# A change to a kernel

A Trainium2 kernel in raw Bass. Each change is traced through the code before it is run; then its result is given, and at the end why.

## The inputs

From the reference program:

~~~python
D_MODEL = 1024
BATCH = 1
SEQ = 512
DEPTH = 2
GRID_W = 64
CTX_LEN = 256
EPS = 1e-6
ROPE_THETA = 10000.0
Q_BLOCK = 128
A_HEADS = 8
A_NOPE = 64
A_ROPE = 32
A_V = 64
A_QK = A_NOPE + A_ROPE
KV_LORA = 256
Q_LORA = 768
A_WIDTH = A_HEADS * A_V
B_HEADS = 4
B_DK = 64
B_DV = 128
B_KW = B_HEADS * B_DK
B_WIDTH = B_HEADS * B_DV
GATE_RANK = 16
GATE_TAU = 16.0
CHUNK = 64
C_HEADS = 16
C_HD = 64
C_WIDTH = C_HEADS * C_HD
WIN_ROWS = 8
WIN_COLS = 16
EVEN_SPLITS = (Q_LORA, KV_LORA, A_ROPE, A_WIDTH, B_KW, B_KW, B_WIDTH, 2 * GATE_RANK, B_WIDTH)
EVEN_IN = sum(EVEN_SPLITS)
ODD_IN = 4 * C_WIDTH
N_EVEN = (DEPTH + 1) // 2
N_ODD = DEPTH // 2
HEAD_DIM = 64
N_HEADS_MOBA = 8
N_HEADS_DIL = 8
N_HEADS_EVEN = N_HEADS_MOBA + N_HEADS_DIL
EVEN_WIDTH = N_HEADS_EVEN * HEAD_DIM
MOBA_BLOCK = 256
MOBA_TOPK = 3
MOBA_Q_CHUNK = 32
DIL_PAIRS = ((128, 1), (512, 4), (2048, 16))
N_HEADS_DIFF = 8
DIFF_HEAD_DIM = 64
DIFF_WIDTH = N_HEADS_DIFF * 2 * DIFF_HEAD_DIM
DIFF_Q_BLOCK = 128
def setup_inputs(seed=0):
    out = dict(first_inputs(seed))
    for name, value in second_inputs(seed + 1).items():
        if name != "x":
            out[name + "_2"] = value
    return out
def setup_inputs(seed=0):
    import zlib
    import numpy as np
    out = dict(_drawn_inputs(seed))
    spreads = {}
    factors = {'norm_g': 2.777,
     'ev_q_norm': 8.0,
     'ev_w_uq': 3.455,
     'ev_kv_norm': 8.0,
     'ev_q_gain': 8.0,
     'ev_k_gain': 8.0,
     'ev_gate_b': 6.049,
     'ev_gla_norm': 5.365,
     'od_q_gain': 8.0,
     'od_k_gain': 8.0,
     'od_rpb': 8.0,
     'even_norm_2': 7.739,
     'odd_lambda_q1_2': 7.984,
     'odd_lambda_k1_2': 5.828,
     'odd_lambda_k2_2': 5.196,
     'odd_subln_2': 3.956,
     'ffn_conv_b_2': 8.0,
     'ffn_norm_2': 3.674}
    for name, (base, spread) in spreads.items():
        noise = np.random.default_rng([zlib.crc32(name.encode()), seed]).standard_normal(out[name].shape)
        drawn = base * np.exp(spread * noise) if base else spread * noise
        out[name] = jnp.asarray(drawn.astype(out[name].dtype))
    for name, factor in factors.items():
        out[name] = (out[name] * factor).astype(out[name].dtype)
    return out
~~~

## The kernel

This version passes the check below. Parts that the changes do not touch are left out, as marked.

~~~python
import math
from contextlib import ExitStack
import numpy as np
import concourse.bass as bass
from concourse import mybir
F32 = mybir.dt.float32
ACT = mybir.ActivationFunctionType
ALU = mybir.AluOpType
AX = mybir.AxisListType
D, L, C = 1024, 512, 256
N = L + C
KC = D // 128
SLOTS, TILE = 8, 1024
D_FF = 2816
FC = D_FF // 128
EPS, DIFF_EPS = 1e-6, 1e-5
LAMBDA_INIT = 0.8 - 0.6 * math.exp(-0.3)
# ... lines 18 to 24 stand in the diff
FIRST_TILE = {}
_at = 0
for _name, _n in STREAM:
    FIRST_TILE[_name] = _at
    _at += _n
# ... lines 30 to 32 left out
for _name, _n in [("ada_b", 48), ("norm_g", 16), ("q_norm", 6), ("kv_norm", 2), ("q_gain", 1), ("k_gain", 1),
# ... lines 34 to 37 left out
NVEC = _at
# ... lines 39 to 45 left out
def program(nc, tokens, cond, weights, vec, con, gate_w, rpb, late, lam_in, out):
    ctx = ExitStack()
    with ctx:
        SB = ctx.enter_context(nc.sbuf_tensor("SB", [128, 53184], F32))
        PS = ctx.enter_context(nc.psum_tensor("PS", [128, 8, 512], F32))
        sems = {}
        def sem(name):
            if name not in sems:
                sems[name] = ctx.enter_context(nc.semaphore(name))
            return sems[name]
# ... lines 56 to 59 left out
        def view(at, chunks, width, parts=128):
            return SB[0:parts, at:at + chunks * width].rearrange("p (c n) -> p c n", c=chunks)
        X = view(area(KC * N), KC, N)
        h_at = area(KC * N)
        H = view(h_at, KC, N)
        H5 = view(h_at, KC, L)
        W = view(area(SLOTS * TILE), SLOTS, TILE)
        con_at = area(NCON)
        vec_at = area(NVEC)
        MOD = SB[:, area(96):top[0]].rearrange("p (c s) -> p c s", s=2)
        MG = SB[:, area(32):top[0]].rearrange("p (c s) -> p c s", s=2)
        STAT = SB[:, area(64):top[0]]
        COND = SB[:, area(16):top[0]]
        ONES = SB[:, area(128):top[0]]
        EPSV = SB[:, area(4):top[0]]
        BIG = top[0]
# ... lines 76 to 78 left out
        def vec_(name, i=0, parts=128):
            if isinstance(i, int):
                return SB[0:parts, vec_at + VEC[name] + i:vec_at + VEC[name] + i + 1]
            return SB[0:parts, bass.ds(i + (vec_at + VEC[name]), 1)]
        IDENT = con_("ident", 128)
        PROJ = view(BIG, EV_CHUNKS, N)
        TMP = BIG + EV_CHUNKS * N
        QH = view(h_at, 8, N, 96)
        KH = view(BIG + GQ * N, 8, N, 96)
        V1 = view(BIG, 6, 512)
        GLOG = view(h_at, 6, 512)
        GVT = view(h_at + 3072, 6, 512)
        KTM = view(TMP, 6, 256)
# ... lines 92 to 97 left out
        def tiles(name, n, body):
# ... lines 99 to 103 left out
            def turn(eng):
# ... lines 105 to 112 left out
                for t in range(head + SLOTS * full, n):
                    body(t // 8, t % 8, (g0 + t) // SLOTS, (g0 + t) % SLOTS)
# ... lines 115 to 124 left out
        for name, n, split in [("ev_in", EV_CHUNKS, "both"), ("uq", 8, "both"), ("ukv", 12, "both"), ("ev_out", 8, "dve"),
                               ("od_q", 8, "both"), ("od_kv", 16, "both"), ("od_z", 8, "both"), ("od_out", 8, "dve"),
                               ("e2_in", 24, "both"), ("e2_out", 8, "dve"), ("up0", 44, "dve"), ("down0", 8, "dve"),
                               ("df_in", 24, "both"), ("df_out", 8, "dve"), ("up1", 44, "dve"), ("down1", 8, "dve")]:
            plan(name, n, split)
        def evacuated(name):
            return ev_base[name][0], ev_base[name][1]
        NAMES = list(ev_base)
        def after(name):
            i = NAMES.index(name) + 1
            return evacuated(NAMES[i]) if i < len(NAMES) else tuple(ev_now)
        def wait_projected(eng, name):
            a, d = after(name)
            eng.wait_ge(sem("evac_act"), a)
            eng.wait_ge(sem("evac_dve"), d)
        def halves(n):
            return [(0, 0, L)] if n == L else [(0, 0, L), (1, L, N)]
        class Chain:
            def __init__(self, eng, name):
                self.eng, self.sem, self.n = eng, sem(name), 0
            def link(self, ins):
# ... lines 146 to 152 stand in the diff
            if d0:
                pe.wait_ge(sem("evac_dve"), d0)
            banks = 8 if ntok == L else 4
            def body(q, s, rnd, slot):
                pe.wait_ge(sem(f"w_ready{slot}"), (rnd + 1) * 16)
                if not (isinstance(q, int) and 8 * q + s < banks):
                    if split == "both":
                        cnt = q * 4 + ((s // 2 - 3) if banks == 8 else ((s - 4) // 2 + 1))
                        pe.wait_ge(sem("evac_dve" if s % 2 else "evac_act"), cnt + (d0 if s % 2 else a0))
# ... lines 162 to 173 stand in the diff
            return PS[0:m, 2 * (s % 4):2 * (s % 4) + 2, :].rearrange("p b n -> p (b n)")[:, 0:N]
        def evac_act(act, name, n, dst, ntok, m=128):
            g0 = FIRST_TILE[name]
            def body(q, s, rnd, slot):
                if s % 2 == 0:
                    act.wait_ge(sem("tile_used"), q * 8 + (g0 + s + 1))
                    act.activation(dst[:, q * 8 + s, 0:ntok], result(s, ntok, m), ACT.Copy)\
                       .then_inc(sem("evac_act"), 1)
            tiles(name, n, body)(act)
        def evac_dve(v, name, n, dst, ntok, m=128):
            g0 = FIRST_TILE[name]
            def body(q, s, rnd, slot):
                if s % 2:
                    v.wait_ge(sem("tile_used"), q * 8 + (g0 + s + 1))
                    v.tensor_copy(dst[:, q * 8 + s, 0:ntok], result(s, ntok, m)).then_inc(sem("evac_dve"), 1)
            tiles(name, n, body)(v)
        def residual_dve(v, name, ntok, gate):
            g0 = FIRST_TILE[name]
            for t in range(8):
                v.wait_ge(sem("tile_used"), g0 + t + 1)
                parts = halves(ntok)
                for b, lo, hi in parts:
                    r = result(t, ntok)[:, lo:hi]
                    if gate is None:
                        last = v.tensor_tensor(X[:, t, lo:hi], r, X[:, t, lo:hi], ALU.add)
                    else:
                        last = v.scalar_tensor_tensor(X[:, t, lo:hi], r, gate(t, b), X[:, t, lo:hi], ALU.mult, ALU.add)
                last.then_inc(sem("evac_dve"), 1)
        norm_no = {}
        def norm(name, chunks):
            if name not in norm_no:
                norm_no[name] = (len(norm_no), sum(c for _, c in norm_no.values()))
                norm_no[name] = (norm_no[name][0], chunks)
            names = list(norm_no)
            i = names.index(name)
            return i, sum(norm_no[x][1] for x in names[:i])
        for _n, _c in [("n_ev", 8), ("n_q", 6), ("n_kv", 2), ("n_od", 8), ("n_e2", 8), ("n_f0", 8),
                       ("n_df", 8), ("n_f1", 8), ("n_fin", 8)]:
# ... lines 212 to 219 stand in the diff
            act.wait_ge(sem("rs_log"), i + 1)
            act.activation(rs, rs, ACT.Exp, scale=-0.5).then_inc(sem("rs_ready"), 1)
        def norm_pe(pe, name, sq, chunks, ntok):
            i, c0 = norm(name, chunks)
            for c in range(chunks):
                pe.wait_ge(sem("squared"), c0 + c + 1)
                for b, lo, hi in halves(ntok):
                    last = pe.matmul(PS[:, b, 0:hi - lo], ONES, sq[:, c, lo:hi], start=(c == 0), stop=(c == chunks - 1))
            last.then_inc(sem("summed"), 1)
        def norm_dve(v, name, src, dst, chunks, ntok, rs, gain):
            i, c0 = norm(name, chunks)
            v.wait_ge(sem("rs_ready"), i + 1)
            for c in range(chunks):
                for b, lo, hi in (halves(ntok) if gain(c, 0) is not gain(c, 1) or ntok == L else [(0, 0, N)]):
                    last = v.scalar_tensor_tensor(dst[:, c, lo:hi], src[:, c, lo:hi], gain(c, b), rs[:, lo:hi],
                                                  ALU.mult, ALU.mult)
                last.then_inc(sem("normed"), 1)
        def wait_normed(eng, name):
            i, c0 = norm(name, 0)
            eng.wait_ge(sem("normed"), c0 + norm_no[name][1])
        def shift_act(act, name, layer):
            i, c0 = norm(name, 0)
            for c in range(KC):
                act.wait_ge(sem("normed"), c0 + c + 1)
                for b, lo, hi in halves(N):
                    last = act.activation(H[:, c, lo:hi], H[:, c, lo:hi], ACT.Identity,
                                          bias=MOD[:, 24 * layer + c, b:b + 1])
                last.then_inc(sem("shifted"), 1)
        class Heads:
            made = []
            normed = rotated = 0
            def __init__(self, src, chunks, ntok, parts=128, normalise=None, width=0, rope=None, tmp=0):
                self.src, self.chunks, self.ntok, self.parts = src, chunks, ntok, parts
                self.ones, self.gain = normalise if normalise else (None, None)
                self.width, self.rope = width, rope
                self.n0, self.r0 = Heads.normed, Heads.rotated
                if normalise:
                    Heads.normed += chunks
                if rope:
                    Heads.rotated += chunks
                self.SQ = view(tmp, 2, ntok, parts)
                self.RS = view(tmp + 2 * ntok, 2, ntok, parts)
                at = tmp + (4 * ntok if normalise else 0)
                self.T1 = view(at, 2, L, parts)
                self.T2 = view(at + 2 * L, 2, L, parts)
# ... lines 265 to 312 left out
            def act(self, act):
                if self.ones is None:
                    return
                def body(i):
                    peeled = isinstance(i, int) and i == 0
                    for j in range(2):
# ... lines 319 to 321 left out
                        ps = PS[0:self.parts, 2 * j:2 * j + 2, :].rearrange("p b n -> p (b n)")[:, 0:self.ntok]
# ... lines 323 to 325 left out
                        act.activation(self.RS[:, j, :], self.RS[:, j, :], ACT.Exp, scale=-0.5).then_inc(sem("h_rs"), 1)
# ... lines 327 to 349 left out
            def wait(self, eng):
                if self.rope:
                    eng.wait_ge(sem("h_done"), self.r0 + self.chunks)
                if self.ones is not None:
                    eng.wait_ge(sem("h_normed"), self.n0 + self.chunks)
        class Turn:
# ... lines 356 to 358 left out
            def __init__(self, blocks, width, split):
                self.blocks, self.width, self.split = blocks, width, split
                self.u0, self.a0, self.d0 = Turn.units, Turn.acts, Turn.dves
                Turn.units += len(blocks)
                Turn.acts += (len(blocks) + 1) // 2 if split else 0
                Turn.dves += len(blocks) // 2 if split else len(blocks)
            def ps(self, u):
# ... lines 366 to 379 left out
            def act(self, act, take):
                for u in range(0, len(self.blocks), 2):
                    act.wait_ge(sem("turned"), self.u0 + u + 1)
                    take(act, u, self.ps(u)).then_inc(sem("turn_act"), 1)
            def dve(self, v, take):
                for u in (range(1, len(self.blocks), 2) if self.split else range(len(self.blocks))):
                    v.wait_ge(sem("turned"), self.u0 + u + 1)
                    take(v, u, self.ps(u)).then_inc(sem("turn_dve"), 1)
            def wait(self, eng):
                if self.split:
                    eng.wait_ge(sem("turn_act"), self.a0 + (len(self.blocks) + 1) // 2)
                    eng.wait_ge(sem("turn_dve"), self.d0 + len(self.blocks) // 2)
                else:
                    eng.wait_ge(sem("turn_dve"), self.d0 + len(self.blocks))
        class Attention:
            steps = heads = mixed = 0
            def __init__(self, i0, i1, q_of, k_of, parts, qtok, ktok, keys, scale, V, vw, vcol, O, ocol, tmp, bias=None,
                         stage_k=True, prep=None, diff=None):
                self.i0, self.n = i0, i1 - i0
                self.q_of, self.k_of, self.parts, self.qtok, self.ktok = q_of, k_of, parts, qtok, ktok
                self.keys, self.scale, self.V, self.vw, self.vcol, self.O, self.ocol = keys, scale, V, vw, vcol, O, ocol
                self.bias, self.stage_k, self.prep, self.diff = bias, stage_k, prep, diff
                self.T = len(keys)
                self.s0, self.h0, self.k0 = Attention.steps, Attention.heads, Attention.mixed
                Attention.mixed += 2 * self.n if stage_k else 0
                Attention.steps += 2 * self.T * self.n
                Attention.heads += 2 * self.n
                w = max(ktok, 512)
                self.P = view(tmp, 2, w)
                self.PT = view(tmp + 2 * w, 2, w)
                self.QS = view(tmp + 4 * w, 2, qtok, parts)
                at = tmp + 4 * w + 2 * qtok
                if stage_k:
                    self.KS = view(at, 2, ktok, parts)
                    at += 2 * ktok
                if bias:
                    self.SM = view(at, 2, w)
                    at += 2 * w
                self.end = at
# ... lines 419 to 429 left out
            def lens(self, t):
                lo, hi = self.keys[t]
# ... lines 432 to 452 left out
            def pe(self, pe):
                T, T2 = self.T, 2 * self.T
                def scores(i, s):
# ... lines 456 to 458 left out
                    if not (isinstance(i, int) and i == 0 and s < 2):
                        pe.wait_ge(sem("masked" if self.bias else "exped"), self.at(i, s, 2) - (self.m_off() if self.bias else 0))
                    lo, hi, n = self.lens(t)
# ... lines 462 to 479 left out
                def values(i, s):
                    a, t = divmod(s, T)
                    lo, hi, n = self.lens(t)
# ... lines 483 to 508 left out
            def act(self, act):
                T, T2 = self.T, 2 * self.T
                def exps(i, s):
# ... lines 512 to 514 left out
                    if not (isinstance(i, int) and i == 0 and s < 2):
                        act.wait_ge(sem("p_turned"), self.at(i, s, 2))
                        act.wait_ge(sem("o_out"), self.at(i, s, 4)) if not (isinstance(i, int) and i == 0 and s < 4) else None
                    src = self.SM[:, s % 2, 0:n] if self.bias else \
# ... lines 519 to 522 left out
                def outs(i, s):
# ... lines 524 to 527 left out
                    act.activation(self.PT[:, s % 2, 0:n],
                                   PS[:, 4:6, :].rearrange("p b n -> p (b n)")[:, 0:n], ACT.Copy).then_inc(sem("p_out"), 1)
# ... lines 530 to 538 left out
            def dve(self, v):
                T, T2 = self.T, 2 * self.T
                def maxima(i, s):
# ... lines 542 to 546 left out
                    ps = PS[:, 2 * (s % 2):2 * (s % 2) + 2, :].rearrange("p b n -> p (b n)")
                    if self.bias:
                        v.wait_ge(sem("exped"), self.at(i, s, 2)) if not (isinstance(i, int) and i == 0 and s < 2) else None
# ... lines 550 to 563 left out
                    else:
                        v.tensor_reduce(STAT[:, 16 + s % 2:17 + s % 2], ps[:, 0:n], AX.X, ALU.max).then_inc(sem("max_raw"), 1)
# ... lines 566 to 568 left out
                def normal(i, s):
# ... lines 570 to 575 left out
                    dst = self.O[:, t, self.ocol(i + self.i0, a)]
                    if self.diff is None:
                        v.tensor_scalar(dst, o, rec, None, ALU.mult).then_inc(sem("o_out"), 1)
                    elif a == 0:
                        v.tensor_scalar(self.diff[0][:, t, :], o, rec, None, ALU.mult).then_inc(sem("o_out"), 1)
                    else:
                        v.tensor_scalar(rec, rec, self.diff[1], None, ALU.mult).then_inc(sem("lam_mixed"), 1)
                        v.wait_ge(sem("lam_mixed"), i * T + (t + 1))
                        v.scalar_tensor_tensor(dst, o, rec, self.diff[0][:, t, :], ALU.mult, ALU.add).then_inc(sem("o_out"), 1)
# ... lines 585 to 596 left out
            def wait(self, eng):
                eng.wait_ge(sem("o_out"), self.s0 + 2 * self.T * self.n)
        cols = lambda w, f: (lambda i, a: bass.ds(f(i, a) * w, w) if not isinstance(f(i, a), int) else slice(f(i, a) * w, f(i, a) * w + w))
# ... lines 600 to 616 left out
        pair = con_("pair_ones", 128)
# ... lines 618 to 686 left out
        RS = SB[:, BIG + 20480:BIG + 20480 + N]
# ... lines 688 to 693 left out
        ready_x0 = lambda e: e.wait_ge(sem("mod_ready"), 1)
# ... lines 695 to 701 left out
        def _(sp):
            sp.dma_start(SB[:, con_at:con_at + NCON], con).then_inc(sem("loaded"), 16)
            sp.dma_start(SB[:, vec_at:vec_at + NVEC], vec).then_inc(sem("loaded"), 16)
            sp.dma_start(COND.rearrange("p (c s) -> p c s", s=2), cond).then_inc(sem("loaded"), 16)
            sp.dma_start(GWB, gate_w).then_inc(sem("loaded"), 16)
            for s in range(SLOTS):
                sp.dma_start(W[:, s, :], weights[s]).then_inc(sem(f"w_ready{s}"), 16)
            sp.dma_start(X[:, :, :], tokens).then_inc(sem("x_in"), 16)
            def weights_until(r0, r1):
                with sp.Fori(r0, r1) as r:
                    for s in range(SLOTS):
                        sp.wait_ge(sem("tile_used"), r * SLOTS + (s + 1 - SLOTS))
                        sp.dma_start(W[:, s, :], weights[r * SLOTS + s]).then_inc(sem(f"w_ready{s}"), 16)
# ... lines 715 to 730 left out
            for g in range(TILES // SLOTS * SLOTS, TILES):
                sp.wait_ge(sem("tile_used"), g + 1 - SLOTS)
                sp.dma_start(W[:, g % SLOTS, :], weights[g]).then_inc(sem(f"w_ready{g % SLOTS}"), 16)
            wait_normed(sp, "n_fin")
            sp.dma_start(out, H5).then_inc(sem("stored"), 16)
            sp.wait_ge(sem("stored"), 16)
        @block.gpsimd
        def _(g):
# ... lines 739 to 743 left out
            wait_projected(g, "uq")
# ... lines 745 to 747 left out
            wait_projected(g, "ukv")
# ... lines 749 to 753 left out
            wait_projected(g, "od_q")
# ... lines 755 to 762 left out
            g.memset(SB[:, BIG + 16640:BIG + 16641], 8.0).then_inc(sem("zero_set"), 1)
# ... lines 764 to 766 left out
            wait_projected(g, "e2_in")
# ... lines 768 to 773 left out
            wait_projected(g, "df_in")
            h_df.pool(g)
            h_df.wait(g)
            turn_vd.wait(g)
            att_df.pool(g)
        @block.tensor
# ... lines 780 to 797 stand in the diff
            for b in range(6):
                last = pe.matmul(PS[:, b, :], GR[0:33, b * 128:b * 128 + 128], GWB, start=True, stop=True)
            last.then_inc(sem("logits"), 1)
            for u in range(9):
                if u >= 2:
                    pe.wait_ge(sem("gla_turned"), u - 1)
                for k in range(4):
                    blk = PROJ[:, GV + k, u * 128:u * 128 + 128] if u < 6 else \
                        PROJ[:, GK + k % 2, (2 * (u - 6) + k // 2) * 128:(2 * (u - 6) + k // 2) * 128 + 128]
                    last = pe.transpose(PS[:, 6 + u % 2, k * 128:k * 128 + 128], blk, IDENT)
                last.then_inc(sem("gla_turn"), 1)
            for z in range(2):
# ... lines 810 to 823 left out
                def outputs(n):
# ... lines 825 to 829 left out
                    for h in range(4):
# ... lines 831 to 833 left out
                        for k in range(2):
                            half = k if z == 0 else 1 - k
# ... lines 836 to 866 left out
            project_pe(pe, "uq", 8, QL, 6, N, 96)
            wait_projected(pe, "uq")
            norm_pe(pe, "n_kv", KV_SQ, 2, N)
            wait_normed(pe, "n_kv")
            for t in range(3):
                g = FIRST_TILE["ukv"] + t
                a0, d0, _ = ev_base["ukv"]
                pe.wait_ge(sem(f"w_ready{g % SLOTS}"), (g // SLOTS + 1) * 16)
                pe.wait_ge(sem("evac_act"), a0 + 2 * t)
                pe.wait_ge(sem("evac_dve"), d0 + 2 * t)
                m = 64 if t < 2 else 128
                for u in range(4):
                    for c in range(2):
                        for b, lo, hi in halves(N):
                            last = pe.matmul(PS[0:m, 2 * u + b, 0:hi - lo],
                                             W[:, g % SLOTS, c * 512 + u * m:c * 512 + u * m + m], KVL[:, c, lo:hi],
                                             start=(c == 0), stop=(c == 1))
                last.then_inc(sem("tile_used"), 1)
            wait_projected(pe, "ukv")
# ... lines 886 to 890 left out
            turn_v1.wait(pe)
            att_mla.pe(pe)
            att_mla.wait(pe)
            turn_o1.pe(pe)
# ... lines 895 to 904 stand in the diff
            h_oq.pe(pe)
            h_oq.wait(pe)
            h_ok.pe(pe)
            h_ok.wait(pe)
            turn_vo.pe(pe)
            turn_vo.wait(pe)
            att_od.pe(pe)
            att_od.wait(pe)
            turn_oo.pe(pe)
# ... lines 914 to 920 stand in the diff
                    pe.wait_ge(sem(f"w_ready{slot}"), (rnd + 1) * 16)
                    for n in range(8):
                        last = pe.matmul(PS[:, n, :], W[:, slot, n * 128:n * 128 + 128], G[:, kc, :], start=start, stop=stop)
                    last.then_inc(sem("tile_used"), 1)
                tiles(f"down{l}", FC - 1, lambda q, s, rnd, slot:
# ... lines 926 to 936 stand in the diff
            turn_ve.pe(pe)
            turn_ve.wait(pe)
            att_e0.pe(pe)
            att_e0.wait(pe)
            att_e1.pe(pe)
            att_e1.wait(pe)
# ... lines 943 to 955 stand in the diff
            turn_vd.pe(pe)
            turn_vd.wait(pe)
            att_df.pe(pe)
            pe.wait_ge(sem("sub_normed"), 1)
# ... lines 960 to 968 stand in the diff
        def _(act):
            chain = Chain(act, "act_chain")
            act.wait_ge(sem("loaded"), 64)
            act.activation(COND, COND, ACT.Silu).then_inc(sem("cond_silu"), 1)
            act.wait_ge(sem("x_in"), 16)
# ... lines 974 to 980 stand in the diff
            chain.link(act.activation(G6, LG, ACT.Abs))
            chain.link(act.activation(G6, G6, ACT.Exp, scale=-1.0))
            act.activation(G6, G6, ACT.Ln, bias=1.0).then_inc(sem("softplus"), 1)
            for z in range(2):
# ... lines 985 to 995 left out
                if z == 0:
                    for n, b in enumerate([4, 5, 0, 1, 2, 3]):
                        act.wait_ge(sem("gla_o"), n + 1)
                        for r in range(2):
                            last = act.activation(OT[:, r:4:2, b * 128:b * 128 + 128],
                                                  PS[:, 2 + r, 0:256].rearrange("p (h n) -> p h n", h=2), ACT.Copy)
                        last.then_inc(sem("gla_out"), 1)
            Z = PROJ[:, ZA:ZA + 8, :]
            act.activation(Z, Z, ACT.Silu).then_inc(sem("z_silu"), 1)
            h_gla.act(act)
            norm_act(act, "n_q", QL, QH_SQ, 6, N, 768, 0, RSQ, lambda e: h_gla.wait(e))
            evac_act(act, "uq", 8, QH, N, 96)
            norm_act(act, "n_kv", KVL, KV_SQ, 2, N, 256, 0, RSQ, lambda e: (e.wait_ge(sem("gla_gated"), 1), wait_projected(e, "uq")))
            for t in range(3):
                act.wait_ge(sem("tile_used"), FIRST_TILE["ukv"] + t + 1)
                for u in (0, 2):
                    dst = KH[0:64, 4 * t + u, :] if t < 2 else VF1[:, u, :]
                    act.activation(dst, result(u, N, 64 if t < 2 else 128), ACT.Copy).then_inc(sem("evac_act"), 1)
            for h in range(8):
                act.activation(KH[64:96, h, :], PROJ[64:96, KROPE, :], ACT.Copy).then_inc(sem("krope_in"), 1)
            h_q.act(act)
            h_q.wait(act)
            h_k.act(act)
# ... lines 1019 to 1025 stand in the diff
            evac_act(act, "od_z", 8, ZO, L)
            h_oq.act(act)
            h_oq.wait(act)
            h_ok.act(act)
            wait_projected(act, "od_z")
            act.activation(ZO, ZO, ACT.Silu).then_inc(sem("z_silu"), 1)
            turn_vo.act(act, lambda e, u, ps: e.activation(VTO[:, u // 2, (u % 2) * 512:(u % 2) * 512 + 512], ps, ACT.Copy))
# ... lines 1033 to 1035 left out
            def ffn_act(l):
                g0 = FIRST_TILE[f"up{l}"]
                def body(q, s, rnd, slot):
                    act.wait_ge(sem("tile_used"), q * 8 + (g0 + s + 1))
                    if not (isinstance(q, int) and 8 * q + s < 4):
                        act.wait_ge(sem("acted"), q * 4 + ((s - 4) // 2 + 1 + FC * l))
                    elif l or True:
                        pass
                    if isinstance(q, int):
                        w2, bb = vec_("conv_w", (l * 3 + 2) * 44 + 8 * q + s), vec_("conv_b", l * 44 + 8 * q + s)
                    else:
                        w2, bb = vec_("conv_w", q * 8 + ((l * 3 + 2) * 44 + s)), vec_("conv_b", q * 8 + (l * 44 + s))
                    act.activation(ACC[:, s % 4, :], PS[:, s, :], ACT.Identity, bias=bb, scale=w2).then_inc(sem("conv_tap"), 1)
                    if s % 2:
# ... lines 1050 to 1056 stand in the diff
            h_e2.wait(act)
            att_e0.act(act)
# ... lines 1059 to 1067 stand in the diff
            act.activation(STAT[:, 28:30], STAT[:, 26:28], ACT.Exp).then_inc(sem("lam_exp"), 1)
            turn_vd.wait(act)
            h_df.wait(act)
            att_df.act(act)
            act.wait_ge(sem("sub_sums"), 1)
# ... lines 1073 to 1097 stand in the diff
                if u == 0:
                    pass
                dst = GVT[:, u, :] if u < 6 else KTM[:, 2 * (u - 6):2 * (u - 6) + 2, :].rearrange("p b n -> p (b n)")
                v.tensor_copy(dst, PS[:, 6 + u % 2, :]).then_inc(sem("gla_turned"), 1)
            v.wait_ge(sem("softplus"), 1)
# ... lines 1103 to 1105 left out
            for z in range(2):
# ... lines 1107 to 1113 left out
                v.scalar_tensor_tensor(QT[:, :, :], QT[:, :, :], 0.125, PROJ[:, GQ:GQ + 2, :], ALU.mult, ALU.mult)
                v.tensor_tensor(KT[:, :, :], KT[:, :, :], PROJ[:, GK:GK + 2, :], ALU.mult)
                v.tensor_tensor(KDEC[:, :, :], KDEC[:, :, :], KTM[:, :, :], ALU.mult).then_inc(sem("gla_qk"), 1)
                def add_out(n):
# ... lines 1118 to 1120 left out
                    for r in range(2):
                        o = OT[:, r:4:2, b * 128:b * 128 + 128]
                        last = v.tensor_tensor(o, o, PS[:, 2 + r, 0:256].rearrange("p (h n) -> p h n", h=2), ALU.add)
                    last.then_inc(sem("gla_out"), 1)
                for n, b in enumerate(order):
# ... lines 1126 to 1128 left out
                    for r in range(2):
                        last = v.scalar_tensor_tensor(ATT[:, n % 2, 256 * r:256 * r + 256].rearrange("p (h n) -> p h n", h=2),
                                                      PS[:, r, 0:256].rearrange("p (h n) -> p h n", h=2), 3e38,
                                                      con_("keep", 128, 128 * z).unsqueeze(1).broadcast_to([128, 2, 128]),
# ... lines 1133 to 1135 left out
                    for k in range(2):
                        s = 2 * n + k
                        half = k if z == 0 else 1 - k
# ... lines 1139 to 1157 left out
            for t in range(3):
                v.wait_ge(sem("tile_used"), FIRST_TILE["ukv"] + t + 1)
                for u in (1, 3):
                    dst = KH[0:64, 4 * t + u, :] if t < 2 else VF1[:, u, :]
                    v.tensor_copy(dst, result(u, N, 64 if t < 2 else 128)).then_inc(sem("evac_dve"), 1)
# ... lines 1163 to 1184 left out
            def ffn_dve(l):
                def body(q, s, rnd, slot):
# ... lines 1187 to 1195 left out
                    v.scalar_tensor_tensor(a[:, 2:L], PS[:, s, 0:L - 2], w0, a[:, 2:L], ALU.mult, ALU.add)\
                     .then_inc(sem("evac_dve"), 1)
                    if s % 2:
                        v.wait_ge(sem("evac_dve"), q * 8 + (ev_base[f"up{l}"][1] + s + 1))
                        v.wait_ge(sem("gate_silu"), q * 4 + (FC * l + s // 2 + 1))
                        v.tensor_tensor(G[:, q * 4 + s // 2, :], a, SG[:, (s // 2) % 2, :], ALU.mult).then_inc(sem("acted"), 1)
                tiles(f"up{l}", 2 * FC, body)(v)
                v.wait_ge(sem("tile_used"), FIRST_TILE[f"down{l}"] + FC)
                for n in range(8):
                    v.tensor_tensor(X[:, n, 0:L], PS[:, n, :], X[:, n, 0:L], ALU.add).then_inc(sem("evac_dve"), 1)
# ... lines 1206 to 1208 left out
            wait_projected(v, "e2_in")
# ... lines 1210 to 1222 left out
            wait_projected(v, "df_in")
# ... lines 1224 to 1228 left out
            v.tensor_reduce(STAT[:, 26:28], P2[:, 0:2, :], AX.X, ALU.add).then_inc(sem("lam_dots"), 1)
# ... lines 1230 to 1238 left out
            v.tensor_reduce(STAT[:, 32:64], SQ, AX.X, ALU.add).then_inc(sem("sub_sums"), 1)
# ... lines 1240 to 1247 left out
def _constants():
# ... lines 1249 to 1264 left out
    for ax in range(2):
        for half in range(2):
            for f in range(8):
                r = 64 + ax * 16 + half * 8 + f
                ang = pos[ax] * inv[f]
                cs[r], sn[r] = np.cos(ang), np.sin(ang)
                rot[r + 8 if half == 0 else r - 8, r] = -1.0 if half == 0 else 1.0
# ... lines 1272 to 1283 left out
    at = 0
# ... lines 1285 to 1292 left out
    ang = np.arange(L, dtype=np.float32)[None] * inv[np.arange(128) % 32][:, None]
    late[:, 2560:2560 + L], late[:, 2560 + L:3584] = np.cos(ang), np.sin(ang)
    return con, late
def kernel(**inputs):
# ... lines 1297 to 1317 stand in the diff
    vals = kv[:, :, :, 64:128].transpose(1, 0, 2, 3).reshape(128, 2, 512)
    dst = weights[FIRST_TILE["ukv"]:FIRST_TILE["ukv"] + 3].reshape(3, 128, 2, 512)
    dst[0, :, :, 0:256], dst[1, :, :, 0:256], dst[2] = keys[:, :, 0], keys[:, :, 1], vals
    stream(a["ev_w_out"][0], "ev_out")
    wo = a["od_w_in"][0]
    stream(wo[:, 0:D], "od_q")
    stream(wo[:, D:3 * D], "od_kv")
    stream(wo[:, 3 * D:], "od_z")
    stream(a["od_w_out"][0], "od_out")
    stream(a["even_w_in_2"][0], "e2_in")
    stream(a["even_w_out_2"][0], "e2_out")
    stream(a["odd_w_qkv_2"][0], "df_in")
    stream(a["odd_w_out_2"][0], "df_out")
    for l in range(2):
        up = a["ffn_w_up_2"][l].reshape(D, 2, FC, 128).transpose(0, 2, 1, 3).reshape(D, 2 * D_FF)
        stream(up, f"up{l}")
        weights[FIRST_TILE[f"down{l}"]:FIRST_TILE[f"down{l}"] + FC] = a["ffn_w_down_2"][l].reshape(FC, 128, D)
    vec = np.zeros((128, NVEC), np.float32)
    def put(name, x, off=0):
        x = x.reshape(-1, min(128, x.size)).T
        vec[:x.shape[0], VEC[name] + off:VEC[name] + off + x.shape[1]] = x
    put("ada_b", a["ada_b"])
# ... lines 1340 to 1380 left out
~~~

## The check

Each version is built for the chip and then run in the instruction-level simulator with its race detector on. The run must end, and the outputs must be finite and agree with the reference within bounds. A version can fail by a data race, a semaphore race, a deadlock, NaN or inf, wrong values, a read of memory that it has not written, or a refusal by the build. The simulator fills memory that was never written with NaN and refuses most reads of bytes that still belong to an earlier tile.

## Change 1, to the kernel above

~~~diff
--- before.py
+++ after.py
@@ -18,7 +18,8 @@
 NEG = -3e38
 QLAT, KVLAT, KROPE, ZA, ZB, GQ, GK, GV, GLR = 0, 6, 8, 9, 13, 17, 19, 21, 25
 EV_CHUNKS = 26
-STREAM = [("ada0", 24), ("ada1", 24), ("ev_in", EV_CHUNKS), ("uq", 8), ("ukv", 3), ("ev_out", 8),
+MIXED = 24
+STREAM = [("ada", 16), ("ev_in", EV_CHUNKS + 32), ("uq", 8), ("ukv", 3), ("ev_out", 8),
           ("od_q", 8), ("od_kv", 16), ("od_z", 8), ("od_out", 8),
           ("e2_in", 24), ("e2_out", 8), ("up0", 2 * FC), ("down0", FC),
           ("df_in", 24), ("df_out", 8), ("up1", 2 * FC), ("down1", FC)]
@@ -146,7 +147,7 @@
                 self.n += 1
                 ins.then_inc(self.sem, 1)
                 self.eng.wait_ge(self.sem, self.n)
-        def project_pe(pe, name, n, src, k, ntok, m=128):
+        def project_pe(pe, name, n, src, k, ntok, m=128, ready=None):
             a0, d0, split = ev_base[name]
             if a0:
                 pe.wait_ge(sem("evac_act"), a0)
@@ -162,12 +163,46 @@
                     else:
                         pe.wait_ge(sem("evac_dve"), q * 8 + (s + 1 - banks + d0))
                 for c in range(k):
+                    if ready and isinstance(q, int) and 8 * q + s == 0:
+                        pe.wait_ge(sem(ready[0]), ready[1] + c + 1)
                     for b, lo, hi in halves(ntok):
                         bank = s if banks == 8 else 2 * (s % 4) + b
                         last = pe.matmul(PS[0:m, bank, 0:hi - lo], W[:, slot, c * 128:c * 128 + m],
                                          src[:, c, lo:hi], start=(c == 0), stop=(c == k - 1))
                 last.then_inc(sem("tile_used"), 1)
             tiles(name, n, body)(pe)
+        def modulate(pe, dst, slot):
+            for c in range(KC):
+                last = pe.matmul(dst, W[:, slot, c * 128:c * 128 + 128], COND[:, 2 * c:2 * c + 2],
+                                 start=(c == 0), stop=(c == KC - 1))
+            last.then_inc(sem("tile_used"), 1)
+        def t_half(t, pair):
+            return t // 2 + 1 if isinstance(t, int) else t.half
+        class Turns:
+            def __init__(self, r, pair):
+                self.number = r * 4 + pair
+                self.half = r * 2 + (pair // 2 + 1)
+                self.used = r * 8 + (16 + 2 * pair + 2)
+        def mixed(eng, group):
+            for t in range(4):
+                group(t, t, 2, 2 * t, 1)
+            with eng.Fori(1, MIXED // 4) as r:
+                for pair in range(4):
+                    group(Turns(r, pair), pair, r + 2, 2 * pair, 1)
+            group(24, 0, 8, 0, 4)
+            group(25, 1, 8, 5, 4)
+        def mixed_take(eng, parity, copy, biased):
+            def group(t, pair, rnd, slot, ada):
+                if pair % 2 != parity:
+                    return
+                static = isinstance(t, int)
+                eng.wait_ge(sem("tile_used"), (16 + 2 * t + 2 if t < 24 else 64 + 5 * (t - 23)) if static else t.used)
+                number = t if static else t.number
+                first = number + 16 if not static or t < 24 else 40 + 4 * (t - 24)
+                for k in range(ada):
+                    biased(first + k, PS[:, 2 * pair + 1, 256 + 2 * k:258 + 2 * k])
+                copy(PROJ[:, number, :], result(pair, N))
+            mixed(eng, group)
         def result(s, ntok, m=128):
             if ntok == L:
                 return PS[0:m, s, :]
@@ -212,8 +247,11 @@
             norm(_n, _c)
         def norm_act(act, name, src, sq, chunks, ntok, width, eps, rs, ready):
             i, c0 = norm(name, chunks)
-            ready(act)
+            if callable(ready):
+                ready(act)
             for c in range(chunks):
+                if not callable(ready):
+                    act.wait_ge(sem("evac_dve"), evacuated(ready)[1] + c + 1)
                 act.activation(sq[:, c, 0:ntok], src[:, c, 0:ntok], ACT.Square).then_inc(sem("squared"), 1)
             act.wait_ge(sem("summed"), i + 1)
             act.activation(rs, result(0, ntok), ACT.Ln, bias=EPSV[:, eps:eps + 1], scale=1.0 / width).then_inc(sem("rs_log"), 1)
@@ -780,18 +818,29 @@
         def _(pe):
             pe.wait_ge(sem("cond_silu"), 1)
             MODP = PS[:, 0, 0:96].rearrange("p (c s) -> p c s", s=2)
-            for r in range(6):
-                for s in range(SLOTS):
-                    pe.wait_ge(sem(f"w_ready{s}"), (r + 1) * 16)
-                    for c in range(KC):
-                        last = pe.matmul(MODP[:, r * SLOTS + s, :], W[:, s, c * 128:c * 128 + 128], COND[:, 2 * c:2 * c + 2],
-                                         start=(c == 0), stop=(c == KC - 1))
-                    last.then_inc(sem("tile_used"), 1)
+            for t in range(16):
+                pe.wait_ge(sem(f"w_ready{t % SLOTS}"), (t // SLOTS + 1) * 16)
+                modulate(pe, MODP[:, t, :], t % SLOTS)
             pe.wait_ge(sem("ones_set"), 3)
             pe.wait_ge(sem("mod_ready"), 1)
             norm_pe(pe, "n_ev", H, KC, N)
-            pe.wait_ge(sem("shifted"), KC)
-            project_pe(pe, "ev_in", EV_CHUNKS, H, KC, N)
+            def group(t, pair, rnd, slot, ada):
+                for k in range(ada + 1):
+                    w = slot + k
+                    pe.wait_ge(sem(f"w_ready{w % SLOTS}"), (rnd + w // SLOTS + 1) * 16)
+                    if k == 0 and not (isinstance(t, int) and t < 4):
+                        pe.wait_ge(sem("evac_dve" if pair % 2 else "evac_act"), t_half(t, pair) - 1)
+                    if k < ada:
+                        modulate(pe, PS[:, 2 * pair + 1, 256 + 2 * k:258 + 2 * k], w % SLOTS)
+                        continue
+                    for c in range(KC):
+                        if isinstance(t, int) and t == 0:
+                            pe.wait_ge(sem("shifted"), c + 1)
+                        for b, lo, hi in halves(N):
+                            last = pe.matmul(PS[:, 2 * pair + b, 0:hi - lo], W[:, w % SLOTS, c * 128:c * 128 + 128],
+                                             H[:, c, lo:hi], start=(c == 0), stop=(c == KC - 1))
+                    last.then_inc(sem("tile_used"), 1)
+            mixed(pe, group)
             wait_projected(pe, "ev_in")
             pe.wait_ge(sem("gate_one"), 1)
             GR = PROJ[:, GLR, :]
@@ -895,10 +944,9 @@
             turn_o1.wait(pe)
             pe.wait_ge(sem("gla_gated"), 1)
             project_pe(pe, "ev_out", 8, PROJ[:, ZA:ZA + 8, :], KC, N)
-            wait_projected(pe, "ev_out")
+            pe.wait_ge(sem("evac_dve"), evacuated("ev_out")[1] + 5)
             norm_pe(pe, "n_od", H, KC, N)
-            pe.wait_ge(sem("shifted"), 2 * KC)
-            project_pe(pe, "od_q", 8, H, KC, L)
+            project_pe(pe, "od_q", 8, H, KC, L, ready=("shifted", KC))
             project_pe(pe, "od_kv", 16, H, KC, N)
             project_pe(pe, "od_z", 8, H, KC, L)
             wait_projected(pe, "od_z")
@@ -914,7 +962,7 @@
             turn_oo.wait(pe)
             project_pe(pe, "od_out", 8, QO, KC, L)
             def ffn_pe(l):
-                project_pe(pe, f"up{l}", 2 * FC, H5, KC, L)
+                project_pe(pe, f"up{l}", 2 * FC, H5, KC, L, ready=("normed", norm(f"n_f{l}", 0)[1]))
                 pe.wait_ge(sem("acted"), FC * (l + 1))
                 wait_projected(pe, f"up{l}")
                 def down(kc, rnd, slot, start, stop):
@@ -926,11 +974,10 @@
                       down(q * 8 + s, rnd, slot, isinstance(q, int) and 8 * q + s == 0, False))(pe)
                 last_g = FIRST_TILE[f"down{l}"] + FC - 1
                 down(FC - 1, last_g // SLOTS, last_g % SLOTS, False, True)
-                wait_projected(pe, f"down{l}")
-            wait_projected(pe, "od_out")
+                pe.wait_ge(sem("evac_dve"), evacuated(f"down{l}")[1] + 2)
+            pe.wait_ge(sem("evac_dve"), evacuated("od_out")[1] + 2)
             norm_pe(pe, "n_e2", H5, KC, L)
-            wait_normed(pe, "n_e2")
-            project_pe(pe, "e2_in", 24, H5, KC, L)
+            project_pe(pe, "e2_in", 24, H5, KC, L, ready=("normed", norm("n_e2", 0)[1]))
             wait_projected(pe, "e2_in")
             h_e2.pe(pe)
             h_e2.wait(pe)
@@ -943,13 +990,11 @@
             turn_oe.pe(pe)
             turn_oe.wait(pe)
             project_pe(pe, "e2_out", 8, OFE, KC, L)
-            wait_projected(pe, "e2_out")
+            pe.wait_ge(sem("evac_dve"), evacuated("e2_out")[1] + 2)
             norm_pe(pe, "n_f0", H5, KC, L)
-            wait_normed(pe, "n_f0")
             ffn_pe(0)
             norm_pe(pe, "n_df", H5, KC, L)
-            wait_normed(pe, "n_df")
-            project_pe(pe, "df_in", 24, H5, KC, L)
+            project_pe(pe, "df_in", 24, H5, KC, L, ready=("normed", norm("n_df", 0)[1]))
             wait_projected(pe, "df_in")
             h_df.pe(pe)
             h_df.wait(pe)
@@ -960,9 +1005,8 @@
             turn_od.pe(pe)
             turn_od.wait(pe)
             project_pe(pe, "df_out", 8, OFE, KC, L)
-            wait_projected(pe, "df_out")
+            pe.wait_ge(sem("evac_dve"), evacuated("df_out")[1] + 2)
             norm_pe(pe, "n_f1", H5, KC, L)
-            wait_normed(pe, "n_f1")
             ffn_pe(1)
             norm_pe(pe, "n_fin", H5, KC, L)
         @block.scalar
@@ -974,7 +1018,8 @@
             act.wait_ge(sem("ones_set"), 3)
             norm_act(act, "n_ev", X, H, KC, N, D, 0, RS, lambda e: e.wait_ge(sem("mod_ready"), 1))
             shift_act(act, "n_ev", 0)
-            evac_act(act, "ev_in", EV_CHUNKS, PROJ, N)
+            mixed_take(act, 0, lambda dst, ps: act.activation(dst, ps, ACT.Copy).then_inc(sem("evac_act"), 1),
+                       lambda c, ps: act.activation(MOD[:, c, :], ps, ACT.Identity, bias=vec_("ada_b", c)))
             act.wait_ge(sem("logits"), 1)
             LG = PS[:, 0:6, :].rearrange("p b n -> p (b n)")
             G6 = GLOG.rearrange("p b n -> p (b n)")
@@ -1019,7 +1064,7 @@
             turn_v1.act(act, lambda e, u, ps: e.activation(V1[:, u, :], ps, ACT.Copy))
             h_k.wait(act)
             att_mla.act(act)
-            norm_act(act, "n_od", X, H, KC, N, D, 0, RS, lambda e: wait_projected(e, "ev_out"))
+            norm_act(act, "n_od", X, H, KC, N, D, 0, RS, "ev_out")
             shift_act(act, "n_od", 1)
             evac_act(act, "od_q", 8, QO, L)
             evac_act(act, "od_kv", 16, KVO, N)
@@ -1050,7 +1095,7 @@
                         act.wait_ge(sem("evac_dve"), q * 8 + (ev_base[f"up{l}"][1] + s))
                         act.activation(SG[:, (s // 2) % 2, :], ACC[:, (s - 1) % 4, :], ACT.Silu).then_inc(sem("gate_silu"), 1)
                 tiles(f"up{l}", 2 * FC, body)(act)
-            norm_act(act, "n_e2", X, H5, KC, L, D, 0, RS[:, 0:L], lambda e: wait_projected(e, "od_out"))
+            norm_act(act, "n_e2", X, H5, KC, L, D, 0, RS[:, 0:L], "od_out")
             evac_act(act, "e2_in", 24, QKVE, L)
             turn_ve.act(act, lambda e, u, ps: e.activation(VTE[:, u // 2, (u % 2) * 512:(u % 2) * 512 + 512], ps, ACT.Copy))
             turn_ve.wait(act)
@@ -1059,9 +1104,9 @@
             att_e0.wait(act)
             att_e1.act(act)
             turn_oe.act(act, lambda e, u, ps: e.activation(OFE[:, u, :], ps, ACT.Copy))
-            norm_act(act, "n_f0", X, H5, KC, L, D, 0, RS[:, 0:L], lambda e: wait_projected(e, "e2_out"))
+            norm_act(act, "n_f0", X, H5, KC, L, D, 0, RS[:, 0:L], "e2_out")
             ffn_act(0)
-            norm_act(act, "n_df", X, H5, KC, L, D, 0, RS[:, 0:L], lambda e: wait_projected(e, "down0"))
+            norm_act(act, "n_df", X, H5, KC, L, D, 0, RS[:, 0:L], "down0")
             evac_act(act, "df_in", 24, QKVE, L)
             turn_vd.act(act, lambda e, u, ps: e.activation(VTE[:, u // 2, (u % 2) * 512:(u % 2) * 512 + 512], ps, ACT.Copy))
             act.wait_ge(sem("lam_dots"), 1)
@@ -1073,25 +1118,27 @@
             chain.link(act.activation(STAT[:, 32:64], STAT[:, 32:64], ACT.Ln, bias=EPSV[:, 1:2], scale=1.0 / 128))
             act.activation(STAT[:, 32:64], STAT[:, 32:64], ACT.Exp, scale=-0.5).then_inc(sem("sub_rs"), 1)
             turn_od.act(act, lambda e, u, ps: e.activation(OFE[:, u, :], ps, ACT.Copy, scale=vec_("subln")))
-            norm_act(act, "n_f1", X, H5, KC, L, D, 0, RS[:, 0:L], lambda e: wait_projected(e, "df_out"))
+            norm_act(act, "n_f1", X, H5, KC, L, D, 0, RS[:, 0:L], "df_out")
             ffn_act(1)
-            norm_act(act, "n_fin", X, H5, KC, L, D, 0, RS[:, 0:L], lambda e: wait_projected(e, "down1"))
+            norm_act(act, "n_fin", X, H5, KC, L, D, 0, RS[:, 0:L], "down1")
         @block.vector
         def _(v):
             chain = Chain(v, "dve_chain")
             v.wait_ge(sem("loaded"), 64)
-            v.wait_ge(sem("tile_used"), 48)
-            chain.link(v.tensor_tensor(MOD, PS[:, 0, 0:96].rearrange("p (c s) -> p c s", s=2),
-                                       SB[:, vec_at:vec_at + 48].unsqueeze(2).broadcast_to([128, 48, 2]), ALU.add))
-            for l in range(2):
-                last = v.scalar_tensor_tensor(MG[:, 8 * l:8 * l + 8, :], MOD[:, 24 * l + 8:24 * l + 16, :], 1.0,
+            v.wait_ge(sem("tile_used"), 16)
+            chain.link(v.tensor_tensor(MOD[:, 0:16, :], PS[:, 0, 0:32].rearrange("p (c s) -> p c s", s=2),
+                                       SB[:, vec_at:vec_at + 16].unsqueeze(2).broadcast_to([128, 16, 2]), ALU.add))
+            def gain_of(l):
+                return v.scalar_tensor_tensor(MG[:, 8 * l:8 * l + 8, :], MOD[:, 24 * l + 8:24 * l + 16, :], 1.0,
                                               SB[:, vec_at + VEC["norm_g"] + 8 * l:vec_at + VEC["norm_g"] + 8 * l + 8]
                                               .unsqueeze(2).broadcast_to([128, 8, 2]), ALU.add, ALU.mult)
-            last.then_inc(sem("mod_ready"), 1)
+            gain_of(0).then_inc(sem("mod_ready"), 1)
             v.wait_ge(sem("mod_ready"), 1)
             norm_dve(v, "n_ev", X, H, KC, N, RS, gain_mod(0))
-            evac_dve(v, "ev_in", EV_CHUNKS, PROJ, N)
+            mixed_take(v, 1, lambda dst, ps: v.tensor_copy(dst, ps).then_inc(sem("evac_dve"), 1),
+                       lambda c, ps: v.tensor_scalar(MOD[:, c, :], ps, vec_("ada_b", c), None, ALU.add))
             wait_projected(v, "ev_in")
+            chain.link(gain_of(1))
             v.memset(PROJ[32:33, GLR, :], 1.0).then_inc(sem("gate_one"), 1)
             for u in range(9):
                 v.wait_ge(sem("gla_turn"), u + 1)
@@ -1297,21 +1344,23 @@
     import concourse.bacc as bacc
     from concourse.bass_utils import run_bass_kernel_spmd
     a = {k: np.asarray(v) for k, v in inputs.items()}
-    def stream(w, name, cols=128):
+    def stream(w, name, cols=128, places=None):
         k, n = w.shape[0] // 128, w.shape[1] // cols
         t = w.reshape(k, 128, n, cols).transpose(2, 1, 0, 3)
-        dst = weights[FIRST_TILE[name]:FIRST_TILE[name] + n].reshape(n, 128, 8, 128)
-        dst[:, :, 0:k, 0:cols] = t
+        for i in range(n):
+            at = places[i] if places else FIRST_TILE[name] + i
+            weights[at].reshape(128, 8, 128)[:, 0:k, 0:cols] = t[i]
     weights = np.zeros((TILES, 128, TILE), np.float32)
-    stream(a["ada_w"][0], "ada0")
-    stream(a["ada_w"][1], "ada1")
     wi = a["ev_w_in"][0]
     at = np.cumsum([0, 768, 256, 32, 512, 256, 256, 512, 32, 512])
     part = [wi[:, at[i]:at[i + 1]] for i in range(9)]
+    ev_at = [17 + 2 * t for t in range(MIXED)] + [68, 73]
     krope, glr = np.zeros((D, 128), np.float32), np.zeros((D, 128), np.float32)
     krope[:, 64:96] = part[2]
     glr[:, 0:32] = part[7]
-    stream(np.concatenate([part[0], part[1], krope, part[3], part[8], part[4], part[5], part[6], glr], axis=1), "ev_in")
+    stream(np.concatenate([part[0], part[1], krope, part[3], part[8], part[4], part[5], part[6], glr], axis=1), "ev_in", 128, ev_at)
+    ada_at = list(range(16)) + [16 + 2 * t for t in range(MIXED)] + [64, 65, 66, 67, 69, 70, 71, 72]
+    stream(np.concatenate([a["ada_w"][0], a["ada_w"][1]], axis=1), "ada", 128, ada_at)
     stream(a["ev_w_uq"][0], "uq", 96)
     kv = a["ev_w_ukv"][0].reshape(2, 128, 8, 128)
     keys = kv[:, :, :, 0:64].transpose(1, 0, 2, 3).reshape(128, 2, 2, 256)
~~~

### Trace

1. The diff, hunk by hunk.
- `STREAM`: `ada0`/`ada1`/`ev_in` (24+24+26) become `ada` 16 and `ev_in` 58, with `MIXED = 24`.
- `project_pe`: a `ready` pair adds waits inside the first tile's `c` loop.
- New helpers `modulate`, `t_half`, `Turns`, `mixed`, `mixed_take`: W slots, PSUM bank pairs, `tile_used`, `evac_*`, MOD and PROJ.
- `norm_act`: a string `ready` gives per-chunk `evac_dve` waits.
- PE prologue: 16 modulation tiles, then `group`; the wait for `shifted` KC moves inside it.
- PE later: smaller waits before `norm_pe` for n_od, n_e2, n_f0, n_df, n_f1 and n_fin; several `wait_normed` move into `ready`.
- ACT: `mixed_take` on parity 0, and string `ready` values.
- DVE: MOD[0:16] first, `gain_of(0)`, `mixed_take` on parity 1, then `gain_of(1)`.
- Host: `stream` gains `places`.

2. Tile numbering. The old total was 24+24+26 = 74 and the new one is 16+58 = 74, so `uq` still starts at 74. Trip t=0: `group(0,0,2,0,1)` uses slots 0 and 1 in round 2, tiles 16 and 17. Trip r=3, pair=2 is t=14: round 5, slots 4 and 5, tiles 44 and 45, and the host has 16+28 = 44 and 17+28 = 45. t=24 uses slots 0..4 of round 8, tiles 64..68, with ev at 68. t=25 uses w=5..9: tiles 69..71 in round 8, then slots 0 and 1 of round 9, tiles 72 and 73. `ada_at` lists 64..67 and 69..72. The ada columns run 0..15, 16..39, then 40..43 and 44..47. All agree.

3. Take counts. t=0 waits `tile_used` 18; t=14 waits r*8+16+2*2+2 = 46; t=24 waits 69; t=25 waits 74. Each modulation and each projection increments once, so 16+2t+2 is the count after group t. There are 13 even and 13 odd groups, which is the `both` split of 26 chunks in `plan`.

4. Are bank pairs reused early? t=4 waits `evac_act` at `4//2+1-1` = 2, so t=0 and t=2 are out. t=14 waits 7, covering even t up to 12. t=25 waits `evac_dve` 12, odd t up to 23. Each exceeds the need for the previous user at t-4, and the PE issued those groups earlier, so nothing is circular. `biased` has no increment of its own, but `copy` follows it on the same engine and increments; the Trainium skill gives ScalarE and VectorE strict FIFO queues. Closed.

5. Inside one group, does the projection destroy the modulation result? The modulation ends in bank 2*pair+1, columns 256..257 (up to 263 with four). The projection then starts at columns 0..255 of that bank. The Trainium skill's PSUM page says the first matmul of a group clears written bits over the bank, not the data. The modulation groups are complete by then, so their values survive to `biased`.

6. Group 0 against the norm. `norm_pe(pe, "n_ev", H, KC, N)` puts the second half's sum in bank 1, columns 0..255, and increments `summed`. ACT then runs `act.activation(rs, result(0, ntok), ACT.Ln, ...)`; `result(0, 768)` spans bank 0 and 256 columns of bank 1. Question: what holds the PE off bank 1 until that read ends?
The old code had `pe.wait_ge(sem("shifted"), KC)` ahead of every projection matmul; `shifted` follows `normed`, which follows `rs_ready`, which follows the Ln.
In the new `group`, t=0, k=0: the only wait is `w_ready0` at (2+0+1)*16 = 48. The `evac` wait is skipped for t<4. Then `k < ada` runs `modulate(pe, PS[:, 1, 256:258], 0)` and `continue`s. The `shifted` waits stand below, in the k=1 loop.

7. Can `w_ready0` order it? Slot 0's round 2 load needs `tile_used` ≥ 2*8+1-8 = 9, met during the first 16 modulation tiles, before `mod_ready`. The load can land while ACT squares the chunks, so 48 may already hold when `summed` fires. No path leads from ACT's Ln to that wait. The PE therefore writes bank 1, eight matmuls on all four quadrants, while ACT may be reading bank 1. Bytes differ (columns 256..257 against 0..255), but the skill's PSUM page says disjoint columns of one bank and quadrant on two engines still collide, with ScalarE reads against TensorE writes among the measured pairs. The access is unordered.

8. Groups t=1..3 write banks 2..7, which the n_ev Ln does not touch, and follow t=0's projection, which waited for `shifted`. Only group 0's modulation is exposed.

9. Are the later `ready` waits similarly late? In `project_pe` the wait at c=0 precedes the first matmul, and `normed` or `shifted` follows the Ln. od_q waits 8+c+1, n_ev having supplied 8. The ordering holds there.

10. Shortened waits: ev_out has four bank pairs, and banks 0 and 1 are last used by t=4, so base+5 fits. The L-wide results use bank t, and `norm_pe` needs only bank 0, so base+2 covers it. Squares of X chunk c wait for residual c+1. Whether QO or OFE overlaps H5 while the projection still reads it rests on left-out lines.

11. MOD: ACT writes even groups and DVE odd ones; `gain_of(1)` follows `wait_projected(v, "ev_in")`, which covers both; later DVE readers follow that wait too, and ACT's `shift_act` for n_od follows through `normed`. The first norm reads only columns 0..15. Ordered.

12. Weighing. The counts, placement and later waits agree. The one open place is group 0's modulation into bank 1 beside ACT's Ln of bank 1, with no semaphore between them. A conflict of this kind would be met before any output exists, so the forecast is an unordered PSUM bank access; the remaining doubt is whether the detector judges disjoint columns by bank.

Verdict before the run: it fails with a data race (chance of passing: 21 in 100).

### Result

The version failed with a data race.

~~~text
PsumBankConflict: PSUM bank conflict (core 0): Activation READ(PS) and the earlier PE WRITE(PS) both use PSUM bank 1, partitions 0-31, and nothing orders them: the earlier instruction is PE instruction #152 and engine Activation is only synchronized with PE instructions through #144.
Prior Instruction I-1237 :  PE Matmult out=[dt.float32@PS_set+768:[[4096, 128], [1, 2]]] in=[dt.float32@SB_set+23527:[[53184, 128], [1, 2]], dt.float32@SB_set+13184:[[53184, 128], [1, 128]]] start_tensor_calc=False stop_tensor_calc=True tile_size=(128, 128) tile_position=(0, 0)  update:S[tile_used]++1
Current Instruction I-7049 : ACT Activation wait:S[summed]>=1 out=[dt.float32@SB_set+44141:[[53184, 128], [1, 768]]] in=[dt.float32@PS_set:[[4096, 128], [1, 768]], dt.float32@SB_set+23657:[[53184, 128], [1, 1]], 0.0009765625, 0] func=ActivationFunctionType.Ln  update:S[rs_log]++1
~~~

## Trying a fix

Steps 6 and 7 found it. Activation's `Ln`, `I-7049`, waits only `summed` and is synchronized through PE #144; PE #152, `I-1237`, ends group 0's `modulate` at `PS_set+768`, bank 1 column 256. `rs_log` follows that read, so the PE must wait for it before `mixed(pe, group)`.

~~~diff
--- before.py
+++ after.py
@@ -841,4 +841,5 @@
                                              H[:, c, lo:hi], start=(c == 0), stop=(c == KC - 1))
                     last.then_inc(sem("tile_used"), 1)
+            pe.wait_ge(sem("rs_log"), 1)
             mixed(pe, group)
             wait_projected(pe, "ev_in")
~~~

The first `Ln` raises `rs_log` to 1 when its read of banks 0 and 1 is complete, so every write of `mixed` follows it. That `Ln` needs only `summed`, already issued by the PE, so no cycle forms; the next `rs_log` increment comes after later PE work. Modulation can still run before `shifted`. The remaining doubt is a second fault that stopped runs hid, likely in the shortened waits that rest on left-out buffer lines. Chance of passing: 77 in 100.

The patched version passed the check.

The pass confirms that waiting for `rs_log` at 1 orders bank 1's write after the `Ln`; the patched version was not run on a chip. The patch cures the fault and gives up only the overlap of group 0's modulation with that `Ln`; modulation ahead of `shifted` stays. The shortened waits ran in the same passing check, but no run tested any of those hunks alone.

## Why change 1 failed

The deciding rule is the message's, which names bank 1 and partitions 0-31: two engines may not use the same PSUM bank and 32-partition quadrant unordered. The Trainium skill's PSUM page agrees: a TensorE write overlapping a ScalarE read of the same bank and quadrant collides even at disjoint columns, with error 1004 and mostly wrong read data. Before the change, `pe.wait_ge(sem("shifted"), KC)` stood ahead of every projection write. On a chip the run can therefore end with that error and wrong values when the two overlap; this version was not run on one.

The trace in hindsight. The forecast was right, and steps 6 and 7 decided it. The counts recheck: 48 for `w_ready0`, 9 for the slot 0 load, and 2, 7 and 12 for the `evac` waits. The doubt in step 12, whether disjoint columns are judged by bank, is settled: the message objects to bank 1 although the Ln reads its columns 0 to 255 and the write is at 256. Step 10 left the placement of `QO` and `OFE` to left-out lines. The patched version passed, so the later shortened waits drew no complaint from this check.

To carry over. When matmul work is moved ahead of a wait that used to guard a whole projection, check each newly early PSUM write by bank and 32-partition quadrant, not by column, against every read or write by another engine that may still be running, such as a read of the preceding step's results.
